# A change to a kernel

A Trainium2 kernel in Tile. Each change is traced through the code before it is run; then its result is given, and at the end why.

## The inputs

From the reference program:

~~~python
D_MODEL = 2048
BATCH = 1
SEQ = 128
DEPTH = 1
DEC_BATCH = 1
DEC_SEQ = 512
PAST_LEN = 128
GRID_W = 64
D_MIX = D_MODEL
D_A = D_MIX // 2
HEAD_A = 64
N_HEADS_A = D_A // HEAD_A
D_B = D_MIX - D_A
N_GROUPS_B = 8
HEAD_B = D_B // N_GROUPS_B
CHUNK = 128
DECAY_LORA = 64
A_LORA = 64
GATE_LORA = 160
C_SHIFT = 3 * D_A + DECAY_LORA + A_LORA + GATE_LORA
P_IN = C_SHIFT + 2 * D_B
D_FF = -(-8 * D_MODEL // (3 * 256)) * 256
RMS_EPS = 1e-6
GN_EPS = HEAD_A * 1e-5
LN_EPS = 1e-5
F32 = jnp.float32
kernel_name = 'hymba_rwkv7_gmlp_flow_step'
_drawn_inputs = setup_inputs
def setup_inputs(seed: int = 0) -> dict:
    key = jax.random.key(seed)
    ks = jax.random.split(key, 32)
    nrm = lambda k, shape, s: jax.random.normal(k, shape, F32) * s
    L = DEPTH
    return {
        'x_prompt': nrm(ks[0], (BATCH, SEQ, D_MODEL), 1.0),
        'x_sample': nrm(ks[1], (DEC_BATCH, DEC_SEQ, D_MODEL), 1.0),
        'state_rwkv': nrm(ks[2], (DEC_BATCH, DEPTH, 2, N_HEADS_A, HEAD_A, HEAD_A), 1.0),
        'c': nrm(ks[3], (DEC_BATCH, D_MODEL), 1.0),
        'c_ctx': nrm(ks[4], (D_MODEL,), 1.0),
        'w_mod': nrm(ks[5], (L, D_MODEL, 6 * D_MODEL), 0.5 * D_MODEL ** -0.5),
        'b_mod': nrm(ks[6], (L, 6 * D_MODEL), 0.02),
        'norm1_g': 1.0 + nrm(ks[7], (L, D_MODEL), 0.05),
        'w_in': nrm(ks[8], (L, D_MODEL, P_IN), D_MODEL ** -0.5),
        'mu_shift': jax.random.uniform(ks[9], (L, 4, C_SHIFT), F32, 0.0, 0.5),
        'w0': jax.random.uniform(ks[10], (L, 2, D_A), F32, -4.0, 1.0),
        'w2': nrm(ks[11], (L, 2, DECAY_LORA, D_A), 0.5 * DECAY_LORA ** -0.5),
        'a0': nrm(ks[12], (L, 2, D_A), 0.5),
        'a2': nrm(ks[13], (L, 2, A_LORA, D_A), 0.5 * A_LORA ** -0.5),
        'g2': nrm(ks[14], (L, GATE_LORA, D_A), GATE_LORA ** -0.5),
        'k_k': 0.85 + nrm(ks[15], (L, D_A), 0.05),
        'k_a': 1.0 + nrm(ks[16], (L, D_A), 0.05),
        'r_k': nrm(ks[17], (L, N_HEADS_A, HEAD_A), 0.1),
        'gn_w': 1.0 + nrm(ks[18], (L, N_HEADS_A, HEAD_A), 0.05),
        'gn_b': nrm(ks[19], (L, N_HEADS_A, HEAD_A), 0.02),
        'gmlp_ln_g': 1.0 + nrm(ks[20], (L, N_GROUPS_B, HEAD_B), 0.05),
        'gmlp_ln_b': nrm(ks[21], (L, N_GROUPS_B, HEAD_B), 0.02),
        'w_spatial': nrm(ks[22], (L, N_GROUPS_B, CHUNK, CHUNK), CHUNK ** -0.5),
        'b_spatial': 1.0 + nrm(ks[23], (L, N_GROUPS_B, CHUNK), 0.05),
        'w_out': nrm(ks[24], (L, D_MIX, D_MODEL), D_MIX ** -0.5),
        'norm2_g': 1.0 + nrm(ks[25], (L, D_MODEL), 0.05),
        'w_ffn_gate': nrm(ks[26], (L, D_MODEL, D_FF), D_MODEL ** -0.5),
        'w_ffn_up': nrm(ks[27], (L, D_MODEL, D_FF), D_MODEL ** -0.5),
        'w_ffn_down': nrm(ks[28], (L, D_FF, D_MODEL), D_FF ** -0.5),
        'final_norm_g': 1.0 + nrm(ks[29], (D_MODEL,), 0.05),
    }
def setup_inputs(seed=0):
    import zlib
    import numpy as np
    out = dict(_drawn_inputs(seed))
    spreads = {}
    factors = {'gn_w': 7.082,
     'gn_b': 21.765,
     'gmlp_ln_g': 7.976,
     'gmlp_ln_b': 31.368,
     'b_spatial': 7.773,
     'norm2_g': 4.023}
    for name, (base, spread) in spreads.items():
        noise = np.random.default_rng([zlib.crc32(name.encode()), seed]).standard_normal(out[name].shape)
        drawn = base * np.exp(spread * noise) if base else spread * noise
        out[name] = __import__('jax').numpy.asarray(drawn.astype(out[name].dtype))
    for name, factor in factors.items():
        out[name] = (out[name] * factor).astype(out[name].dtype)
    return out
~~~

## The kernel

This version passes the check below. Parts that the changes do not touch are left out, as marked.

~~~python
import itertools
import math
from contextlib import ExitStack
import concourse.bass as bass
import concourse.tile as tile
from concourse import mybir
from concourse.masks import make_identity
from concourse._compat import with_exitstack
F32 = mybir.dt.float32
F32R = mybir.dt.float32r
BF16 = mybir.dt.bfloat16
AF = mybir.ActivationFunctionType
ALU = mybir.AluOpType
AX = mybir.AxisListType
PSUM = bass.MemoryType.PSUM
DRAM = bass.MemoryType.DRAM
P = 128
D = 2048
KB = D // P
T = 640
NT = T // P
HALF = T // 2
CH = 64
NCH = T // CH
LAT = 512
SEG = ((0, LAT, 0), (LAT, T, 1))
LATC = [0, 1, 2, 3, 4, 5, 6, 7]
CTXC = [8, 9]
DA = 1024
NPAIR = DA // P
CSH = 3360
DFF = 5632
NFF = DFF // P
RMS_EPS = 1e-6
GN_EPS = 64 * 1e-5
LN_EPS = 1e-5
LEAD = 2
AMIN = 1.5
ADIV = 12.0
RAW = 4
SMIN = 3.0
GRAN = (1, 3)
SDIV = 9.0
HOLD = 68
WAIT = 20
SUBST = 4.6
MODR = 15.5
TOGETHER = 2
PATIENCE = 2.0
SLACK = 1.0
NREC = 8
CHK = (3, 3, 4, 4, 4, 4)
POOLK = (3,)
LAG = 4
LAST_LAG = 3
ROWO = 4
RAWB = 13
# ... lines 58 to 63 stand in the diff
GC0 = math.sqrt(2.0 / math.pi)
GC1 = 0.044715
C_MU = 0
C_MU2 = 96
C_MU3 = 104
C_W0 = 108
C_A0 = 124
C_KK = 140
C_KA = 148
C_RK = 156
C_GW = 164
C_GB = 172
C_N1 = 180
C_N2 = 196
NPRM = 212
F_R, F_G, F_X, F_Z, F_T, REC = 0, 128, 256, 384, 512, 576
class Op:
    RATE = {"tensor_tensor_scan": 2.1, "memset": 0.85, "tensor_scalar": 0.52, "tensor_scalar_mul": 0.52,
            "tensor_scalar_max": 1.0, "tensor_copy": 0.52}
    @staticmethod
    def run_of(x):
        n = 1
        for step, count in reversed(list(x.ap)[1 if x.space != DRAM else 0:]):
            if step != n:
                break
            n *= count
        return n
    def __init__(self, eng, name, fn, args, kw):
        ap = lambda x: hasattr(x, "tensor")
        self.eng, self.run = eng, lambda: fn(*args, **kw)
        outs = [x for x in (kw.get("out", args[0] if args else None), kw.get("accum_out")) if ap(x)]
        rest = [x for k, x in [*enumerate(args), *kw.items()] if ap(x) and not any(x is y for y in outs)]
        self.writes, self.reads = {x.tensor.name for x in outs}, {x.tensor.name for x in rest}
        self.stored = {x.tensor.name for x in outs if x.space == DRAM}
        n = max(math.prod(x.shape[1:]) for x in outs + rest)
        self.bytes, self.tiling = 0, None
        if name == "dma_start":
            run = min(self.run_of(x) for x in (outs[0], args[1]))
            self.bytes = 4 * math.prod(outs[0].shape) * min(4.0, max(1.0, 64 / run))
            self.cost = 0.5 if eng == "SP" else 0.65
        elif eng == "DVE":
            self.cost = 0.16 + 1e-3 * n * self.RATE.get(name, 1.03)
        elif eng == "ACT":
            self.cost = 0.2 + 0.83e-3 * n + 0.09 * any(ap(kw.get(k)) for k in ("scale", "bias"))
        elif eng == "POOL":
            self.cost = 0.05 + 1e-3 * n if name == "memset" else 0.2 + 0.185 * n
        else:
            lhs, rhs = args[1], args[2]
            q = lambda m: 32 if m <= 32 else 64 if m <= 64 else P
            self.tiling = (q(lhs.shape[0]), q(lhs.shape[1])) if name == "matmul" else (P, P)
            n = math.prod(rhs.shape[1:])
            share = P * P // (self.tiling[0] * self.tiling[1])
            least = {1: 0.108, 4: 0.05, 16: 0.016}[share] if self.tiling != (P, 32) else 0.08
            self.cost = max(least, (n / 2400 + 0.0133 if rhs.dtype == F32R else n / 1200) / share)
class Kept:
    def __init__(self, pool, bufs=1):
        self.pool, self.bufs, self.past = pool, bufs, {}
    def tile(self, shape, dtype, name, tag=None, bufs=None):
        kw = dict(tag=tag) if tag else {}
        t = self.pool.tile(shape, dtype, name=name, **kw, **({"bufs": bufs} if bufs else {}))
        old = self.past.setdefault(tag or name, [])
        old.append(t.tensor.name)
        if len(old) > (bufs or self.bufs):
            PRED[t.tensor.name] = old[-1 - (bufs or self.bufs)]
        return t
PRED = {}
class Deferred:
    def __init__(self, eng, engine):
        self.eng, self.engine = eng, engine
    def __getattr__(self, name):
        fn = getattr(self.engine, name)
        return lambda *args, **kw: Op(self.eng, name, fn, args, kw)
class Ring:
    def __init__(self, pool, tag, bufs):
        self.pool, self.tag, self.bufs, self.live = pool, tag, bufs, []
    def free(self):
        while self.live and self.live[0][1]:
            self.live.pop(0)
        return len(self.live) < self.bufs
    def tile(self, shape, dtype, name):
        assert self.free()
        t = self.pool.tile(shape, dtype, tag=self.tag, name=name, bufs=self.bufs)
        self.live.append([t, False])
        return t
# ... lines 148 to 161 left out
    def tile(self, shape, dtype, name):
        tag = self.idle.pop(0)
        t = self.pool.tile(shape, dtype, tag=tag, name=name)
        self.busy[id(t)] = tag, t
        return t
# ... lines 167 to 173 left out
    def tile(self, shape, dtype, name, tag=None, **kw):
        t = dict(tag=tag) if tag else {}
        return self.of.get(tag or name, self.rest).tile(shape, dtype, name=name, **t, **kw)
# ... lines 177 to 270 left out
def flow_step(ctx: ExitStack, tc, x_prompt, x_sample, state_rwkv, c, c_ctx, w_mod, b_mod,
# ... lines 272 to 275 left out
    V, S, G, TE = nc.vector, nc.scalar, nc.gpsimd, nc.tensor
# ... lines 277 to 297 left out
    V.tensor_tensor_scan(out=mask[:, CH:P], data0=ones16, data1=I2, initial=0.0,
                         op0=ALU.mult, op1=ALU.add)
# ... lines 300 to 305 left out
    G.memset(mhalf, -0.5)
# ... lines 307 to 310 left out
    def rsqrt(out, in_):
        return G.tensor_tensor(out=out, in0=in_, in1=bcast(mhalf, in_), op=ALU.pow)
    prm = cp.tile([P, NPRM], F32, name="prm")
    modc = {g: cp.tile([P, KB, 2], F32, name=f"modc{g}") for g in (2, 3, 4, 5)}
    cT = cb.tile([P, 2 * KB + 32], F32, name="cT")
    bcols = cb.tile([P, 4, KB], F32, name="bcols")
    d_o = dp.tile([KB, P, T], F32, name="d_o")
    d_x1 = dp.tile([KB, P, T], F32, name="d_x1")
# ... lines 319 to 335 left out
    def mod_cols(pspool, ms, out, tag="pt"):
        pt = pspool.tile([P, 4, P], F32, tag=tag, name="ptm")
        for cb in range(4):
            TE.transpose(pt[:, cb, :], ms[:, cb * P:(cb + 1) * P], ident)
# ... lines 340 to 344 left out
    def win(ps, kbs, hi, lo, hf, start, stop):
        s = slice(HALF * hf, HALF * hf + HALF)
        for k, kb in enumerate(kbs):
            TE.matmul(ps, hi[:, k, :], h_hi[:, kb, s], start=start and k == 0, stop=False)
            TE.matmul(ps, hi[:, k, :], h_lo[:, kb, s], start=False, stop=False)
            TE.matmul(ps, lo[:, k, :], h_hi[:, kb, s], start=False, stop=stop and kb == kbs[-1])
# ... lines 351 to 367 left out
    with ExitStack() as ph:
        ph.enter_context(tc.manual_schedule(engines={mybir.EngineType.PE, mybir.EngineType.Pool}))
        p0 = ph.enter_context(tc.tile_pool(name="p0", bufs=1))
# ... lines 371 to 387 left out
        V.tensor_scalar(th0, th0, 0.5, 0.5, op0=ALU.mult, op1=ALU.add)
        V.tensor_mul(crow, crow, th0)
        pc = ps0.tile([P, 4, P], F32, tag="pt", name="pc")
        TE.transpose(pc[:, 0, 0:32], crow, ident[0:32, 0:32])
        G.memset(cT, 0.0)
        cT3 = cT[:, 0:2 * KB].rearrange("p (k v) -> p k v", v=2)
# ... lines 394 to 396 left out
        TE.transpose(pp[:, 0, 0:112], rowC, ident[0:112, 0:112])
        bmod = p0.tile([P, 2, KB], F32, name="bmod")
# ... lines 399 to 402 left out
        xnT = p0.tile([P, KB, T], F32, name="xnT")
        ss, rs = (p0.tile([P, NT], F32, name=n) for n in ("ss", "rs"))
        for t in range(NT):
            xt, c1 = xall[:, t, :], slice(t, t + 1)
            S.activation(junk, xt, AF.Square, accum_out=ss[:, c1])
            V.tensor_scalar(ss[:, c1], ss[:, c1], 1.0 / D, RMS_EPS, op0=ALU.mult, op1=ALU.add)
            rsqrt(rs[:, c1], ss[:, c1])
            V.tensor_scalar_mul(xt, xt, rs[:, c1])
        def turn_x(t):
            for q in range(4):
                pt = ps0.tile([P, 4, P], F32, tag="pt", name="ptx")
                for b in range(4):
                    TE.transpose(pt[:, b, :], xall[:, t, (4 * q + b) * P:(4 * q + b + 1) * P], ident)
# ... lines 416 to 418 left out
        G.memset(rowB, 0.0)
        G.memset(rowA, 0.0)
        nA = C_W0
        def rows():
            for m in range(4):
                G.dma_start(rowA[C_MU + 24 * m:C_MU + 24 * m + 24, :],
                                  mu_shift[0, m, 0:3072].rearrange("(r p) -> r p", p=P))
                G.dma_start(rowA[C_MU2 + 2 * m:C_MU2 + 2 * m + 2, :],
                                  mu_shift[0, m, 3072:3328].rearrange("(r p) -> r p", p=P))
                G.dma_start(rowA[C_MU3 + m:C_MU3 + m + 1, 0:32], mu_shift[0, m:m + 1, 3328:3360])
            for off, src in ((C_W0, w0[0].rearrange("d (r p) -> (d r) p", p=P)),
# ... lines 430 to 436 left out
                G.dma_start(rowB[off - nA:off - nA + src.shape[0], :], src)
        def params():
            pp = ptE.tile([P, 4, P], F32, tag="ptE", name="pp")
            TE.transpose(pp[:, 0, :], rowA, ident)
            TE.transpose(pp[:, 1, :], rowB, ident)
# ... lines 442 to 444 left out
        mc = p0.tile([P, 2, KB, 2], F32, name="mc")
        SEGS = (range(0, 2), range(2, 4), range(4, 8), range(8, 12), range(12, 16))
        def modulation(g, kbs):
# ... lines 448 to 451 left out
            for q in range(n):
# ... lines 453 to 455 left out
                for i in range(rows):
                    k = 2 * (rows * q + i)
                    TE.matmul(pm[32 * (i % 4):32 * (i % 4) + 2, 0:n * P], cT[:, k:k + 2], wt[:, i, :],
# ... lines 459 to 464 left out
            for cb in range(n):
                TE.transpose(pt[:, cb, :], ms[:, cb * P:(cb + 1) * P], ident)
# ... lines 467 to 474 left out
        def products(kbs):
            n, first, last = len(kbs), kbs[0] == 0, kbs[-1] == KB - 1
# ... lines 477 to 500 left out
                hf = p0b.tile([P, T], F32, name="hf")
# ... lines 502 to 513 left out
        h_hi = hpool.tile([P, KB, T], F32R, tag="h_hi", name="h_hi")
        h_lo = hpool.tile([P, KB, T], F32R, tag="h_lo", name="h_lo")
# ... lines 516 to 519 left out
        for before, kbs in zip(SEGS, SEGS[1:]):
# ... lines 521 to 607 left out
    oV, oS, oG, oT, oQ = (Deferred(*x) for x in (("DVE", V), ("ACT", S), ("POOL", G), ("PE", TE), ("SP", nc.sync)))
# ... lines 609 to 638 left out
        for hf in range(2):
# ... lines 640 to 670 left out
    def take_k(pr, p, read):
# ... lines 672 to 678 left out
        sq = bk.tile([P, T], F32, tag="t1", name="sqk", bufs=2)
        yield oS.activation(sq, nkk, AF.Square)
        yield slots.free
        pn = slots.tile([P, NT, 2], F32, "pN")
        yield [oT.matmul(pn[:, t, :], sq[:, t * P:(t + 1) * P], bones[:, 0:P:CH], start=True, stop=True) for t in range(NT)]
# ... lines 684 to 687 left out
        rb = bp.tile([P, NT, 2, CH], F32, tag="t2", name="rb", bufs=1)
# ... lines 689 to 698 left out
        for d in range(2):
# ... lines 700 to 715 left out
            L = bp.tile([P, T], F32, tag="t2", name="L", bufs=1)
# ... lines 717 to 831 left out
    def gelu2(xx, g):
        ring = g >= 7
        if ring:
            yield prw.free
            sq = prw.tile([P, T], F32, "praw")
        else:
            sq = bp.tile([P, T], F32, tag="u2", name="gq", bufs=1)
        yield oS.activation(sq, xx, AF.Square)
        yield oV.tensor_scalar(sq, sq, GC1, 1.0, op0=ALU.mult, op1=ALU.add)
        yield oV.tensor_mul(sq, sq, xx)
        yield oS.activation(sq, sq, AF.Tanh, scale=GC0)
        yield oV.scalar_tensor_tensor(out=xx, in0=sq, scalar=1.0, in1=xx, op0=ALU.add, op1=ALU.mult)
        if ring:
            prw.done(sq)
    vts = [None] * 8
    def take_gv(vv, g, read):
# ... lines 848 to 865 left out
        sq = bp.tile([P, NT, P], F32, tag="u2", name="gsq", bufs=1)
        yield oS.activation(sq, vt, AF.Square)
        va = gs.tile([P, NT], F32, name="gva")
        yield oV.tensor_reduce(out=va, in_=sq, axis=AX.X, op=ALU.add)
# ... lines 870 to 898 left out
    G.memset(A1_, 0.0)
    G.memset(TB, 0.0)
# ... lines 901 to 988 left out
    def mod_all():
        n = 0
        for g in (2, 4, 3, 5):
            for kb in range(KB):
# ... lines 993 to 996 left out
                yield [oT.matmul(pmod[32 * j:32 * j + 2, :], cT[:, 2 * kb:2 * kb + 2], quad[:, j, :],
                                start=(kb == 0), stop=(kb == KB - 1), tile_position=(0, 32 * j)) for j in range(4)]
# ... lines 999 to 1030 left out
        for hf in range(2):
# ... lines 1032 to 1056 left out
    def wides():
        for n in range(N0, len(pieces)):
# ... lines 1059 to 1063 left out
            for hf in range(2):
# ... lines 1065 to 1068 left out
                for k in range(4):
                    kb = 4 * q + k
                    three = [oT.matmul(halves[hf], hi[:, k, :], h_hi[:, kb, s], start=(kb == 0), stop=False),
                             oT.matmul(halves[hf], hi[:, k, :], h_lo[:, kb, s], start=False, stop=False),
                             oT.matmul(halves[hf], lo[:, k, :], h_hi[:, kb, s], start=False, stop=(kb == KB - 1))]
# ... lines 1074 to 1120 left out
        def tile(shape, dtype, tag, name):
            pool = xau if tag in UPPER else xal
            return pool.tile(shape, dtype, tag=tag, name=name)
    UPPER = [f"x1_{m}" for m in range(6)] + ["rs2"]
    x1T = [xap.tile([P, T], F32, tag=f"x1_{m}", name="x1T") for m in reversed(range(KB))][::-1]
# ... lines 1126 to 1145 left out
    def wout(m, q):
# ... lines 1147 to 1149 left out
        for hf in range(2):
            s = slice(HALF * hf, HALF * hf + HALF)
            for k in range(4):
                kb = 8 + 4 * q + k
                TE.matmul(halves[hf], hi[:, k, :], o_hi[kb][:, s], start=(k == 0), stop=False)
                TE.matmul(halves[hf], hi[:, k, :], o_lo[kb][:, s], start=False, stop=False)
                last_w[0] = done_m[m, q] = TE.matmul(halves[hf], lo[:, k, :], o_hi[kb][:, s], start=False, stop=(k == 3))
                yield 0.4
            add_out(m, halves, hf)
    def add_out(m, halves, hf=None):
# ... lines 1160 to 1166 left out
    with ExitStack() as ph:
        sm = ph.enter_context(tc.tile_pool(name="sm", bufs=2))
        rw = ph.enter_context(tc.tile_pool(name="rw", bufs=1))
        pws = ph.enter_context(tc.tile_pool(name="pws", bufs=2, space=PSUM))
        pu = ph.enter_context(tc.tile_pool(name="pu", bufs=1, space=PSUM))
        po = ph.enter_context(tc.tile_pool(name="po", bufs=1, space=PSUM))
        py = ph.enter_context(tc.tile_pool(name="py", bufs=1, space=PSUM))
# ... lines 1174 to 1176 left out
        gr = rw.tile([P, T], F32, tag="sq", name="gr")
# ... lines 1178 to 1210 left out
        def swap(src):
            ps = pws.tile([P, 2, CH], F32, tag="ws", name="swap")
            for d in range(2):
                for h in range(2):
                    TE.matmul(ps[hsl(h), d, :], src[hsl(h), d, :], I2[hsl(h), :], start=True, stop=True)
# ... lines 1216 to 1218 left out
        def recur(p):
# ... lines 1220 to 1227 left out
            def outputs():
# ... lines 1229 to 1231 left out
                def states(e, r, ST, **kw):
                    for d in range(2):
                        for h in range(2):
                            TE.matmul(ys[d][hsl(h), e, :], r[hsl(h), d, F_R + CH:F_R + P], ST[hsl(h), d, :], **kw)
                def chunk(e, r, **kw):
                    for d in range(2):
                        for h in range(2):
                            TE.matmul(ys[d][hsl(h), e, :], r[:, d, F_G + CH * h:F_G + CH * h + CH],
# ... lines 1240 to 1254 left out
            for step in range(len(LATC)):
# ... lines 1256 to 1259 left out
                for e, (ctx_, ST) in enumerate(act):
                    r = recs[p, ctx_, step]
                    if ST is not None:
                        for d in range(2):
                            for h in range(2):
                                TE.matmul(ws[osl(h), e, d, :], r[hsl(h), d, F_R:F_R + CH], ST[hsl(h), d, :],
# ... lines 1266 to 1276 left out
                for e, ((ctx_, ST), W) in enumerate(zip(act, Ws)):
                    r = recs[p, ctx_, step]
                    for d in range(2):
                        for h in range(2):
                            q = osl(h)
                            TE.matmul(both[q, e, d, :], r[q, d, F_T:F_T + CH],
# ... lines 1283 to 1289 left out
                ss, made = pws.tile([P, 2, 2, CH], F32, tag="ws", name="s_ps"), []
                for e, ch in enumerate(act):
# ... lines 1292 to 1302 left out
                    for d in range(2):
                        for h in range(2):
                            TE.matmul(ss[hsl(h), e, d, :], r[:, d, F_X + CH * h:F_X + CH * h + CH],
                                      r[:, d, F_Z + CH * h:F_Z + CH * h + CH], start=True, stop=True)
                    made.append((e, ch, ge, SG))
                for e, ch, ge, SG in made:
                    SN = sm.tile([P, 2, CH], F32, tag="ST", name="SN", bufs=10)
                    for d in range(2):
                        if SG is None:
                            V.tensor_scalar_mul(SN[:, d, :], ss[:, e, d, :], ge[:, d])
                        else:
                            V.scalar_tensor_tensor(out=SN[:, d, :], in0=ss[:, e, d, :], scalar=ge[:, d], in1=SG[:, d, :],
# ... lines 1315 to 1320 left out
        def finish(p):
# ... lines 1322 to 1330 left out
            def centred(d):
                y, ys = u.Y[:, d], u.ys[:, d]
                G.tensor_scalar(ys, ys, 1.0 / CH, None, op0=ALU.mult)
                for (a, b) in hv:
                    G.tensor_tensor(out=y[:, a:b], in0=y[:, a:b], in1=bc(ys[:, a:b], b - a), op=ALU.subtract)
            def squares(d):
                y, ys = u.Y[:, d], u.ys[:, d]
                sq = rw.tile([P, NCH, CH], F32, tag="sq", name="sq")
                for (a, b) in hv:
                    S.activation(sq[:, a:b], y[:, a:b], AF.Square)
                    V.tensor_reduce(out=ys[:, a:b], in_=sq[:, a:b], axis=AX.X, op=ALU.add)
            def power(d):
                ys = u.ys[:, d]
                G.tensor_scalar(ys, ys, 1.0 / CH, GN_EPS, op0=ALU.mult, op1=ALU.add)
                rsqrt(ys, ys)
            def scaled(d):
                y, ys = u.Y[:, d], u.ys[:, d]
                for (a, b) in hv:
                    G.tensor_tensor(out=y[:, a:b], in0=y[:, a:b], in1=bc(ys[:, a:b], b - a), op=ALU.mult)
                    if d:
                        G.tensor_tensor(out=y[:, a:b], in0=y[:, a:b], in1=u.Y[:, 0, a:b], op=ALU.add)
# ... lines 1352 to 1371 left out
            for (a, b) in hv:
                yield
                ps = po.tile([P, 5, CH], F32, tag="g", name="pO")
                for cc in range(a, b):
                    for h in range(2):
                        TE.matmul(ps[hsl(h), cc - a, :], u.Y[hsl(h), 1, cc, :], I2[hsl(h), :], start=True, stop=True)
# ... lines 1378 to 1380 left out
            for hf in range(2):
# ... lines 1382 to 1385 left out
                for i, (l, r) in enumerate(four):
                    TE.matmul(ps, l, r[:, s], start=i == 0, stop=i == 3)
# ... lines 1388 to 1391 left out
        def wout_b():
            for q in range(2):
# ... lines 1394 to 1396 left out
                for m in range(KB):
# ... lines 1398 to 1404 left out
                    for n, c in enumerate(wout(m, q)):
                        if q == 0 and n in (2, 6):
                            t0, t1 = ((0, 4), (4, 5))[n // 4]
                            ps = po.tile([P, 4, P], F32, tag="g", name="pxT")
                            for t in range(t0, t1):
                                TE.transpose(ps[:, t - t0, :], xc[:, t, :], ident)
# ... lines 1411 to 1429 left out
                next(gate, None)
            if hop == OFF * nxt and nxt < NPAIR:
                act.append((nxt, recur(nxt)))
                nxt += 1
            for p, gen in sorted(act, key=lambda x: 2 - (hop - OFF * x[0]) % 3):
                if next(gen, None) is None:
                    act.remove((p, gen))
                    ends.append((p, finish(p)))
            m3.run(m3.left / (hops - hop - WTAIL))
        assert not act
        for kb in range(ends[0][0]):
            o_load(kb)
        while ends:
            for x in list(ends):
                if next(x[1], 0) == 0:
                    ends.remove(x)
                    o_load(x[0])
            m3.run(1.2)
        m3.drain()
    cbx.close()
    xcx, xdx, gux = ExitStack(), ExitStack(), ExitStack()
    dh = ctx.enter_context(tc.tile_pool(name="dh", bufs=1))
    gu = gux.enter_context(tc.tile_pool(name="gu", bufs=2))
    xdp = xdx.enter_context(tc.tile_pool(name="xdp", bufs=1))
    X = {}
    t1, t2 = slice(0, HALF), slice(HALF, T)
    PORD = (1, 2, 3, 7, 5, 6, 4)
    def xpool(i, j):
        return xep if i < 3 and j < 4 else xcp if j < 4 else xdp
    JORD = (6, 7, 0, 1, 2, 3, 4, 5)
    SPARE = ["rs2"] + [f"x1_{m}" for m in (15, 0, 8, 1, 9, 2, 10, 3, 11, 4, 12)]
    def operand(i, j, src):
        m = JORD.index(j)
        if i in (3, 6, 7) and m >= 4:
            x = xap.tile([P, 2, HALF], F32R, tag=SPARE[3 * (m - 4) + (3, 7, 6).index(i)], name="xo")
        else:
            k = m if i in (3, 6, 7) else j
            x = xpool(i, k).tile([P, 2, HALF], F32R, tag=f"xo{i}_{k}", name="xo")
        S.copy(x[:, 0, :], src)
        V.tensor_sub(x[:, 1, :], src, x[:, 0, :].bitcast(F32))
        X[i, j] = x
    rs = rsp.tile([P, T], F32, tag="rs2", name="rs2")
    def first_half(j):
        for kb in (j, j + 8):
            x = x1T[kb]
            G.tensor_tensor(out=x[:, t1], in0=x[:, t1], in1=rs[:, t1], op=ALU.mult)
            V.tensor_scalar(x[:, t1], x[:, t1], modc[4][:, kb, 0:1], modc[3][:, kb, 0:1], op0=ALU.mult, op1=ALU.add)
        operand(1, j, x1T[j][:, t1])
        operand(2, j, x1T[j + 8][:, t1])
    ORDER = tuple(f for p in range(NFF // 2) for f in (p, p + NFF // 2))
    PLAIN = ((0, 0, (0,)), (1, 0, (0,)), (0, 1, (0,)), (1, 1, (0, 1)), (0, 1, (1,)), (0, 0, (1,)), (1, 0, (1,)))
    PW, READY, gus = [], [], [gu, dh]
    def load_plain():
        for n, q, _ in PLAIN:
            for w, k0 in ((w_ffn_gate, 0), (w_ffn_gate, 8), (w_ffn_up, 0), (w_ffn_up, 8)):
                pool, bufs = (gus[0], RAWB) if gus else (st, 3)
                raw = pool.tile([P, 4, P], F32, tag="raw", name="raw", bufs=bufs)
                f, r0 = ORDER[n], (k0 + 4 * q) * P
                nc.sync.dma_start(raw, w[0, r0:r0 + 512, f * P:f * P + P].rearrange("(k p) n -> p k n", p=P))
                PW.append(raw)
                yield
    first = load_plain()
    turn4 = itertools.cycle(range(4))
    def parts(raw, nk=4):
        pool, kw = (gus[-1], dict(bufs=1)) if gus and next(turn4) == 3 else (st, {})
        hi = pool.tile([P, 4, P], F32R, tag="hi", name="hi", **kw)
        lo = pool.tile([P, 4, P], F32R, tag="lo", name="lo", **kw)
        S.copy(hi[:, 0:nk], raw[:, 0:nk])
        V.tensor_sub(lo[:, 0:nk], raw[:, 0:nk], hi[:, 0:nk].bitcast(F32))
        return hi, lo
    with ExitStack() as ph:
        np_ = ph.enter_context(tc.tile_pool(name="np", bufs=2))
        pss = ph.enter_context(tc.tile_pool(name="pss", bufs=1, space=PSUM))
        pb2 = ph.enter_context(tc.tile_pool(name="pb2", bufs=2, space=PSUM))
        ones = np_.tile([P, P], F32, name="ones", bufs=1)
        V.memset(ones, 1.0)
        V.tensor_scalar_add(modc[4], modc[4], 1.0)
        V.tensor_tensor(out=modc[4], in0=modc[4],
                        in1=prm[:, C_N2:C_N2 + KB].unsqueeze(2).to_broadcast([P, KB, 2]), op=ALU.mult)
        ss = [pss.tile([P, HALF], F32, name=f"ss{hf}") for hf in range(2)]
# ... lines 1510 to 1516 stand in the diff
                S.activation(rs[:, s], rs[:, s], AF.Sqrt)
                V.reciprocal(rs[:, s], rs[:, s])
        def fetched_w():
            for n in range(4 * KB):
                raw = st.tile([P, 4, P], F32, tag="raw", name="raw", bufs=3)
                m, q = divmod(n % (2 * KB), 2)
                nc.sync.dma_start(raw, w_out[0, 4 * q * P:(4 * q + 4) * P, m * P:(m + 1) * P].rearrange("(k p) n -> p k n", p=P))
                pool, kw = (np_, dict(bufs=1)) if n % 4 == 3 else (st, {})
                hi = pool.tile([P, 4, P], F32R, tag="hi", name="hi", **kw)
                lo = pool.tile([P, 4, P], F32R, tag="lo", name="lo", **kw)
                S.copy(hi, raw)
                V.tensor_sub(lo, raw, hi.bitcast(F32))
                yield hi, lo
        pieces_w = fetched_w()
        soon = [next(pieces_w) for _ in range(2)]
        for hf in range(2):
            s = slice(HALF * hf, HALF * hf + HALF)
            for m in range(KB):
                pool = pbig if m % 2 == 0 else pb2
                ps = pool.tile([P, HALF], F32, tag="big", name="big")
                for q in range(2):
                    hi, lo = soon.pop(0)
                    soon.extend(itertools.islice(pieces_w, 1))
                    for k in range(4):
                        kb = 4 * q + k
                        TE.matmul(ps, hi[:, k, :], o_hi[kb][:, s], start=(kb == 0), stop=False)
                        TE.matmul(ps, hi[:, k, :], o_lo[kb][:, s], start=False, stop=False)
                        TE.matmul(ps, lo[:, k, :], o_hi[kb][:, s], start=False, stop=(kb == 7))
# ... lines 1545 to 1557 stand in the diff
            READY.append(parts(PW.pop(0)))
        while sqs:
            stats()
    obx.close()
    xcp = xcx.enter_context(tc.tile_pool(name="xcp", bufs=1, side="right"))
# ... lines 1563 to 1569 stand in the diff
            operand(i, j, x[:, t2])
    def sums(j):
        a11, a21, a12, a22 = x1T[j][:, t1], x1T[j][:, t2], x1T[j + 8][:, t1], x1T[j + 8][:, t2]
        s3 = gu.tile([P, HALF], F32, tag="s3", name="s3")
        V.tensor_sub(s3, a11, a21)
        operand(7, j, s3)
        V.tensor_add(a21, a21, a22)
        V.tensor_sub(a11, a21, a11)
        operand(6, j, a11)
        V.tensor_sub(a12, a12, a11)
        operand(3, j, a12)
    pP = ctx.enter_context(tc.tile_pool(name="pP", bufs=8, space=PSUM))
    hooks, lag = [], [LAG]
    def tick():
        while len(hooks) > lag[0]:
            hooks.pop(0)()
    def combined(out, a, b, nk=4):
        for o, p, q in zip(out, a, b):
            G.tensor_tensor(out=o[:, 0:nk], in0=p[:, 0:nk], in1=q[:, 0:nk], op=ALU.subtract)
    CP, DONE = {}, {}
    def plain(e):
        n, q, hs = PLAIN[e]
        for u in range(2):
            for b in range(2):
                hi, lo = READY.pop(0)
                next(loads, None)
                if PW:
                    READY.append(parts(PW.pop(0)))
                elif len(ahead) < 2:
                    ahead.append(parts(WB[2, "11", len(ahead)]))
                for h in hs:
                    if (n, u, h) not in CP:
                        CP[n, u, h] = pP.tile([P, 512], F32, tag="P", name="C")[:, 0:HALF]
                    ps, i = CP[n, u, h], ((1, 2), (5, 4))[h][b]
                    for k in range(4):
                        xk = X[i, 4 * q + k]
                        m = DONE.get((n, u, h), 0)
                        DONE[n, u, h] = m + 3
                        TE.matmul(ps, hi[:, k, :], xk[:, 0, :], start=m == 0, stop=False)
                        TE.matmul(ps, hi[:, k, :], xk[:, 1, :], start=False, stop=False)
                        TE.matmul(ps, lo[:, k, :], xk[:, 0, :], start=False, stop=m == 45)
    def plain_out(n, h):
        if h == 0:
            acts.append(xap.tile([P, T], F32, tag=f"x1_{6 + n}", name="act"))
        pa, dst = tmp("pa"), acts[n][:, (t1, t2)[h]]
        S.activation(pa, CP[n, 0, h], AF.Silu)
        V.tensor_mul(dst, pa, CP[n, 1, h])
        if h == 0:
            nc.sync.dma_start(d_op[0, n], dst)
    def first_blocks():
        plain(0)
        plain(1)
        for j in range(4, 8):
            second_half(j)
        plain(2)
        plain(3)
        for j in range(4):
            second_half(j)
        for j in JORD[:2]:
            sums(j)
        for n in range(2):
            plain_out(n, 0)
        plain(4)
        plain(5)
        for j in JORD[2:4]:
            sums(j)
        plain(6)
        for j in JORD[4:]:
            sums(j)
        for n in range(2):
            plain_out(n, 1)
        for j in JORD:
            operand(5, j, x1T[j][:, t2])
        stores(0)
    def fresh(i):
        return pP.tile([P, 512], F32, tag="P", name=f"P{i}")[:, 0:HALF], False
    ahead = []
    def seven(b11, b12, b21, b22, x, hook, nk=4, bank=fresh, last=True, then=()):
        def combine(out, a, b):
            combined(out, a, b, nk)
# ... lines 1650 to 1659 left out
        for o, i in enumerate(PORD):
            ps, filled = bank(i)
            nq = len(b11)
            for q in range(nq):
# ... lines 1664 to 1669 left out
                for k in range(nk):
                    xk = x(i, 4 * q + k)
                    f, l = q == 0 and k == 0 and not filled, q == nq - 1 and k == nk - 1 and last
                    TE.matmul(ps, hi[:, k, :], xk[:, 0, :], start=f, stop=False)
                    TE.matmul(ps, hi[:, k, :], xk[:, 1, :], start=False, stop=False)
                    TE.matmul(ps, lo[:, k, :], xk[:, 0, :], start=False, stop=l)
# ... lines 1676 to 1698 left out
    def load_ops(c):
# ... lines 1700 to 1711 left out
        def part(i):
            for k, n, t in got[i]:
                for q in range(n):
                    XD[i, k + q] = x = new(i, k + q)
                    S.copy(x[:, 0, :], t[:, q, :])
                    (G if (k + q) in POOLK else V).tensor_tensor(out=x[:, 1, :], in0=t[:, q, :],
# ... lines 1718 to 1752 left out
    def stores(p):
        a, b = acts
        a11, a21, a12, a22 = a[:, t1], a[:, t2], b[:, t1], b[:, t2]
        s3 = gu.tile([P, HALF], F32, tag="s3", name="s3", bufs=2)
        put = lambda i, src: nc.sync.dma_start(d_op[p, i - 1], src)
        G.tensor_tensor(out=s3, in0=a11, in1=a21, op=ALU.subtract)
        put(7, s3)
        G.tensor_tensor(out=a21, in0=a21, in1=a22, op=ALU.add)
        whole.append((p, 4, a22))
        G.tensor_tensor(out=a11, in0=a21, in1=a11, op=ALU.subtract)
        put(6, a11)
        whole.append((p, 5, a21))
        G.tensor_tensor(out=a12, in0=a12, in1=a11, op=ALU.subtract)
# ... lines 1766 to 1779 left out
    class Gate:
        def __init__(self, f):
            self.f, self.ps = f, {}
        def __call__(self, o, p):
# ... lines 1784 to 1792 left out
            elif o == 4:
                self.act = act = (gu.tile([P, T], F32, tag="act3", name="act", bufs=1) if f % 3 == 2 else
                                  xap.tile([P, T], F32, tag=f"x1_{6 + f % 3}", name="act"))
                S.copy(act[:, t2], ps[5])
                V.tensor_add(act[:, t1], ps[3], act[:, t2])
            elif o == 5:
# ... lines 1799 to 1803 left out
                V.tensor_add(act[:, t2], act[:, t2], pq)
# ... lines 1805 to 1840 left out
    dn = ctx.enter_context(tc.tile_pool(name="dn", bufs=1))
# ... lines 1842 to 1865 left out
    class Last:
# ... lines 1867 to 1873 left out
        def __call__(self, o, p):
# ... lines 1875 to 1883 left out
            elif o == 4:
                act = self.cs[1]
                S.copy(act[:, t2], ps[5])
                V.tensor_add(act[:, t1], ps[3], act[:, t2])
            elif o == 5:
# ... lines 1889 to 1892 left out
                V.tensor_add(act[:, t2], act[:, t2], pq)
                self.out(1, 0)
            elif o == 6:
                nc.sync.dma_start(acc[:, n, 5 * HALF:5 * HALF + 256],
                                  final_norm_g[n * 256:(n + 1) * 256].partition_broadcast(P))
                V.tensor_add(self.cs[0][:, t2], ps[4], self.tp[:, 1])
# ... lines 1899 to 1901 left out
        def rows(self):
            n, cs = self.n, self.cs
            for q0 in (0, 2, 4):
                nt = min(2, NT - q0)
                pr = pP.tile([P, 2, 256], F32, tag="P", name="prd")
                for t in range(nt):
                    for m in range(2):
                        TE.transpose(pr[:, t, m * P:(m + 1) * P], cs[m][:, (q0 + t) * P:(q0 + t + 1) * P], ident)
# ... lines 1910 to 1917 left out
    def filled(n, i):
        k = fill.index((n, i))
        for m, j in fill[k:k + 2]:
            if (m, j) not in banks:
                banks[m, j] = ps = fresh(j)[0]
                x = XD[1, 0][:, 0, :]
                TE.matmul(ps, x[:, 0:P], x, start=True, stop=False)
# ... lines 1925 to 1930 left out
        final, turn, after = c == NC - 1, s % 8 == 7 and c < NC - 1, s % 8 == 0 and c > 0
# ... lines 1932 to 1970 left out
    rs = dn.tile([P, NT], F32, name="rse")
    V.tensor_reduce(out=rs, in_=sse, axis=AX.X, op=ALU.add)
    V.tensor_scalar(rs, rs, 1.0 / D, RMS_EPS, op0=ALU.mult, op1=ALU.add)
    rsqrt(rs, rs)
    fg = acc[:, :, 5 * HALF:5 * HALF + 256]
    for t in range(NT):
        for h in range(2):
            out = fin.tile([P, 4, 256], F32, tag=f"out{h}", name="out")
            src, f = (ap[:, 4 * h:4 * h + 4] for ap in (acc[:, :, t * 256:(t + 1) * 256], fg))
            if t == 1 or t == 3:
                S.activation(out, src, AF.Copy, scale=rs[:, t:t + 1])
                G.tensor_tensor(out=out, in0=out, in1=f, op=ALU.mult)
            else:
                V.scalar_tensor_tensor(out=out, in0=src, scalar=rs[:, t:t + 1], in1=f, op0=ALU.mult, op1=ALU.mult)
# ... lines 1985 to 2010 left out
~~~

## The check

Each version is built for the chip and then run in the instruction-level simulator with its race detector on. The run must end, and the outputs must be finite and agree with the reference within bounds. A version can fail by a data race, a semaphore race, a deadlock, NaN or inf, wrong values, a read of memory that it has not written, or a refusal by the build. The simulator fills memory that was never written with NaN and refuses most reads of bytes that still belong to an earlier tile. Tile gives a tile its slot at its first write; tiles of one tag take their slots in the order in which the code first writes them, while other ready work may be reordered; a deadlock over slots is found when the kernel is built.

## Change 1, to the kernel above

~~~diff
--- before.py
+++ after.py
@@ -58,6 +58,7 @@
 WTAIL = -12
 OFF = 8
 MB = 6
+ADDED = KB - 2
 KCOST = 35.0
 GORD = (0, 1, 1, 2, 2, 3, 3, 8)
 KAP = math.exp(-0.5)
@@ -1510,7 +1511,7 @@
         sqs = []
         def stats():
             hf, m, sq = sqs.pop(0)
-            TE.matmul(ss[hf], ones, sq, start=(m == 0), stop=(m == KB - 1))
+            TE.matmul(ss[hf], ones, sq, start=(m == ADDED - 1), stop=(m == KB - 1))
             if m == KB - 1:
                 s = slice(HALF * hf, HALF * hf + HALF)
                 V.tensor_scalar(rs[:, s], ss[hf], 1.0 / D, RMS_EPS, op0=ALU.mult, op1=ALU.add)
@@ -1545,13 +1546,18 @@
                 if hf and m == KB - 1:
                     for _ in range(3):
                         next(first)
-                if len(sqs) > hf:
+                if sqs and (len(sqs) > hf or sqs[0][0] < hf and m):
                     stats()
                 add_out(m, [ps, ps], hf)
                 nc.sync.dma_start(d_x1[m][:, s], x1T[m][:, s])
-                sq = np_.tile([P, HALF], F32, tag="sq2", name="sq2", bufs=3)
+                if m == 0:
+                    total = np_.tile([P, HALF], F32, tag="sqs", name="sqs", bufs=1)
+                sq = total if m == 0 else np_.tile([P, HALF], F32, tag="sq2", name="sq2", bufs=2)
                 S.activation(sq, x1T[m][:, s], AF.Square)
-                sqs.append((hf, m, sq))
+                if 0 < m < ADDED:
+                    G.tensor_tensor(out=total, in0=total, in1=sq, op=ALU.add)
+                if m >= ADDED - 1:
+                    sqs.append((hf, m, total if m < ADDED else sq))
                 if hf and m % 2:
                     first_half(m // 2)
         for _ in range(2):
@@ -1563,7 +1569,7 @@
     def second_half(j):
         for kb, i in ((j, 5), (j + 8, 4)):
             x = x1T[kb]
-            V.tensor_tensor(out=x[:, t2], in0=x[:, t2], in1=rs[:, t2], op=ALU.mult)
+            G.tensor_tensor(out=x[:, t2], in0=x[:, t2], in1=rs[:, t2], op=ALU.mult)
             for (lo, hi, v) in ((HALF, LAT, 0), (LAT, T, 1)):
                 S.activation(x[:, lo:hi], x[:, lo:hi], AF.Identity, scale=modc[4][:, kb, v:v + 1],
                              bias=modc[3][:, kb, v:v + 1])
~~~

### Trace

1. The diff, hunk by hunk.
 - Hunk 1: new module constant `ADDED = KB - 2`, which is 14 since `KB = D // P` is 16.
 - Hunk 2: the `start` flag of the matmul into `ss[hf]` (PSUM pool `pss`) moves from m == 0 to m == 13.
 - Hunk 3: the condition for calling `stats()`; a new SBUF tile `total` (tag "sqs", bufs=1, `[P, 320]` F32); "sq2" goes from bufs=3 to 2; a new Pool add `total += sq`; `sqs.append` only for m >= 13.
 - Hunk 4: in `second_half`, `x[:, t2] * rs[:, t2]` moves from `V` to `G`.

2. The queue `sqs` at hf = 0.
 - m = 0..12: nothing is appended, so `sqs` is empty and the leading `sqs and` makes the condition falsy without indexing `sqs[0]`.
 - m = 13: the append is `(0, 13, total)`, since 13 < 14.
 - m = 14: length 1 > 0, so `stats` pops (0,13); then (0,14,sq) is appended.
 - m = 15: pops (0,14), appends (0,15,sq).
 At hf = 1:
 - m = 0: length 1 > 1 is false, and `sqs[0][0] < hf and m` gives 0, so no call.
 - m = 1: the second clause holds, so (0,15) is popped and `rs[:, t1]` is computed.
 - m = 2..13: empty until (1,13) is appended.
 - m = 14: length 1 > 1 is false and 1 < 1 is false, so no call; (1,14) is appended.
 - m = 15: length 2 > 1, pops (1,13); (1,15) is appended.
 - `while sqs` then pops (1,14) and (1,15).
 Every entry is consumed once, in order.

3. Does the accumulation group in PSUM begin correctly? For each hf the matmuls are m = 13, 14, 15, in that order. `start` is true only for 13 (`ADDED - 1`), and `stop` only for 15. The Trainium skill's page on PSUM says the first matmul with its flag clears the bank's bits and overwrites, and later ones add. The first write to `ss[hf]` is therefore the flagged one, so no stale or NaN content enters. The two `ss` tiles have different names in `pss`, and two live PSUM tiles are each padded to a bank, so the start of `ss[1]` at (hf 1, m 15) cannot clear bits under `ss[0]`. In any case `ss[0]` was finished at m = 1.

4. Is each square counted exactly once? At m = 0, `sq` is `total`, and `S.activation(sq, x1T[m][:, s], AF.Square)` seeds it without an add, because `0 < m` is false. For m = 1..13 the Pool adds `sq`, with 13 included since 13 < 14. The append for m = 13 comes after that add and passes `total`. m = 14 and 15 add nothing to `total` and pass their own `sq`. The sum over partitions through `ones` is linear, so `ss` holds all sixteen blocks. Only the fp32 rounding order differs, and that is harmless beside an rms over 2048 values. The count closes on 14 + 1 + 1 = 16.

5. Can `total`, with one buffer, be overwritten before it is read? The hf = 0 tile has its last reader in `stats` at (hf 0, m 14). The hf = 1 tile is requested at m = 0 and first written by the ACT square there, after that reader has been issued. The write waits on the PE read's completion, through the slot release that Tile generates. Step 2 shows (0,13) popped two trips earlier than m = 0 of hf = 1.

6. Can "sq2", with two buffers, run out?
 - The tiles are m = 1..15 per hf. For m <= 13 the only reader is the Pool add, issued in the same trip.
 - hf 0, m 14 is read by PE at m 15; hf 0, m 15 is read at hf 1, m 1.
 - The hf 1, m 1 tile takes the slot of hf 0, m 14, already read. The hf 1, m 2 tile takes that of hf 0, m 15, whose reader went out at m 1, before the trip-1 tile.
 - hf 1, m 14 and m 15 are both live at the end, which is exactly two, and no third follows.
 No request waits for a reader issued later.

7. Is space unchanged? Before: 3 × 1280 B for "sq2". After: 2 × 1280 B plus 1 × 1280 B for "sqs". The total stays 3840 B per partition.

8. Are the new Pool instructions legal and ordered? `total`, `sq`, `x1T` and `rs` are SBUF F32 tiles of 128 partitions. `rs` is filled by DVE from `ss`, so no PSUM operand reaches Pool. The in-place form `out=total, in0=total` uses identical access patterns, elementwise. The Trainium skill warns in its GPSIMD page that consecutive Pool instructions are not a barrier between Q7 cores; core k serves the same sixteen partitions in each add, so no read crosses to another core's output. The ACT square to Pool add and Pool add to PE matmul edges are RAW dependencies on whole tiles, which Tile covers with semaphores.

9. Could the Pool queue's order lock up? Its neighbours at odd m of hf = 1 are `first_half`'s two multiplies on `x[:, t1]`, needing `rs[:, t1]`. That is produced at m = 1 before `first_half(0)` in the same trip. The Pool add at trip m waits for the ACT square, hence for `add_out` of that trip, whose PE matmuls are already issued. All its predecessors come earlier in code order, so a queue held in program order makes no cycle.

10. Does `second_half` on Pool read settled data? It runs from `first_blocks`, after `while sqs: stats()` has written all of `rs[:, t2]`. It overwrites `x[:, t2]`, which an earlier `nc.sync.dma_start(d_x1[m][:, s], x1T[m][:, s])` reads and the square reads; both are WAR hazards on a tracked tile. ACT Identity then reads Pool's output, the next tracked edge. The tag "rs2" in `SPARE` is first reused by `operand(3, 2, ...)` in `sums(JORD[4:])`, after all eight `second_half` calls, so its old readers on Pool have been issued by then.

11. Could a new name collide? `total` is a local of `flow_step`, assigned at m == 0 of each half before use. Any other use in lines left out cannot be judged here; the printed lines show none.

12. Weighing. No fault follows from the printed code. The riskiest new access is the rewrite of the single-buffer `total` at hf = 1, m = 0, closed by `stats()` popping (0,13) at hf = 0, m = 14. Next is the moved `start` flag, closed by `m >= ADDED - 1` guarding the append. The forecast is that the version runs to the end with agreeing values.

Verdict before the run: it passes the check (chance of passing: 93 in 100).

### Result

The version passed the check.

## Why change 1 passed

A near version read memory that it had not written, or went out of bounds:

~~~text
RuntimeError: Attempt to read data for sbuf tensor rs2_18993 (id: 1850) accessed memory that's potentially conflicting with
  - XT_12669 (line 124, id: 1238)
  - XT_12710 (line 124, id: 1245)
~~~

From that version to this one:

~~~diff
--- before.py
+++ after.py
@@ -1547,5 +1547,5 @@
                     for _ in range(3):
                         next(first)
-                if len(sqs) > hf:
+                if sqs and (len(sqs) > hf or sqs[0][0] < hf and m):
                     stats()
                 add_out(m, [ps, ps], hf)
~~~

The place most likely to break is `first_half(m // 2)`. From hf = 1, m = 1 onward, it makes Pool read `rs[:, t1]`. Only `stats()` popping `(0, 15)` writes that half of `rs`.

Hunk 3 of the change keeps this right with `sqs and (len(sqs) > hf or sqs[0][0] < hf and m)`. At hf = 1, m = 1 the queue holds only `(0, 15)`. The first clause, 1 > 1, is false, while the second holds because 0 < 1 and m is 1. `stats()` therefore runs earlier in the same trip than `first_half(0)`.

The near version kept `len(sqs) > hf`. The change appends nothing for m = 0 to 12, so the length stays 1 until `(1, 13)` joins, and `(0, 15)` is popped only at m = 14. `first_half` has by then been called at m = 1, 3, 5, 7, 9, 11 and 13, seven times. Its reads come before any write to that half. The message names a read of `rs2`, the tag of `rs`, in conflict with the older tiles `XT`, which fits this; it does not name the reading instruction, likely the Pool multiply.

The old per-trip append made the length 2 after m = 0, so the old condition already popped at m = 1. The deciding rule comes from code order and the simulator's refusal.

On a chip. No chip run of this version is shown, and a pass in the simulator leaves that open.

The trace in hindsight. Steps 2 and 9 decided it: step 2 puts the pop of `(0,15)` at hf = 1, m = 1, and step 9 places `rs[:, t1]` before `first_half(0)` in that trip. Step 12 ranked the one-buffer `total` as the riskiest new access, whereas the near version's run shows the read of `rs` to be the fragile one. The pass settles, for this build and simulator run, the slot doubts of steps 5 and 6 and the Pool queue doubt of step 9. It also settles the name doubt of step 11, which rested on left-out lines.

To carry over. When a change makes appends to a deferred-work queue rarer, replay its length test by hand and find the trip that pops the entry producing a value. Compare that trip with the first reader's trip.
